# A change to a kernel

A Trainium2 kernel in raw Bass. Each change is traced through the code before it is run; then its result is given, and at the end why.

## The inputs

From the reference program:

~~~python
D_MODEL = 1024
BATCH = 1
SEQ = 256
DEPTH = 2
GRID_W = 64
CTX_LEN = 256
N_HEADS = 8
QK_NOPE = 64
QK_ROPE = 32
V_DIM = 64
Q_RANK = 384
KV_RANK = 256
QK_DIM = QK_NOPE + QK_ROPE
ROPE_BASE = 10000.0
Q_BLOCK = 128
CONV_WIDTH = 512
CONV_K = 3
FOURIER_GROUPS = 4
FOURIER_GROUP_CH = 128
FOURIER_WIDTH = FOURIER_GROUPS * FOURIER_GROUP_CH
N_EXPERTS = 32
TOP_K = 4
F_EXPERT = 256
F_SHARED = 256
ROUTED_SCALE = 2.5
N_BRANCHES = 3
EPS = 1e-6
KV_END = KV_RANK + QK_ROPE
Q_END = KV_END + Q_RANK
CB_END = Q_END + CONV_WIDTH
CC_END = CB_END + CONV_WIDTH
CX_END = CC_END + CONV_WIDTH
FOUR_END = CX_END + FOURIER_WIDTH
PROJ_WIDTH = FOUR_END + N_BRANCHES * D_MODEL
kernel_name = "hybrid_mla_conv_fourier_moe_dit"
_drawn_inputs = setup_inputs
def setup_inputs(seed: int = 0) -> dict:
    key = jax.random.key(seed)
    ks = jax.random.split(key, 29)
    f32 = jnp.float32
    def nrm(k, shape, scale):
        return jax.random.normal(k, shape, f32) * scale
    D, L = D_MODEL, DEPTH
    return {
        "x": nrm(ks[0], (BATCH, SEQ, D), 1.0),
        "c": nrm(ks[1], (BATCH, D), 1.0),
        "ctx": nrm(ks[2], (BATCH, CTX_LEN, D), 1.0),
        "c_ctx": nrm(ks[3], (D,), 1.0),
        "w_ada": nrm(ks[4], (L, D, 6 * D), 0.5 * D ** -0.5),
        "b_ada": nrm(ks[5], (L, 6 * D), 0.02),
        "g_pre_mix": 1.0 + nrm(ks[6], (L, D), 0.02),
        "g_post_mix": 1.0 + nrm(ks[7], (L, D), 0.02),
        "g_pre_ffn": 1.0 + nrm(ks[8], (L, D), 0.02),
        "g_post_ffn": 1.0 + nrm(ks[9], (L, D), 0.02),
        "w_in": nrm(ks[10], (L, D, PROJ_WIDTH), D ** -0.5),
        "b_gate": nrm(ks[11], (L, N_BRANCHES * D), 0.02),
        "g_q": 1.0 + nrm(ks[12], (L, Q_RANK), 0.02),
        "w_uq": nrm(ks[13], (L, Q_RANK, N_HEADS * QK_DIM), Q_RANK ** -0.5),
        "g_kv": 1.0 + nrm(ks[14], (L, KV_RANK), 0.02),
        "w_ukv": nrm(ks[15], (L, KV_RANK, N_HEADS * (QK_NOPE + V_DIM)), KV_RANK ** -0.5),
        "w_mla_out": nrm(ks[16], (L, N_HEADS * V_DIM, D), (N_HEADS * V_DIM) ** -0.5),
        "conv_w": nrm(ks[17], (L, CONV_K, CONV_WIDTH), CONV_K ** -0.5),
        "w_conv_out": nrm(ks[18], (L, CONV_WIDTH, D), CONV_WIDTH ** -0.5),
        "w_four_out": nrm(ks[19], (L, FOURIER_WIDTH, D), FOURIER_WIDTH ** -0.5),
        "w_out": nrm(ks[20], (L, D, D), D ** -0.5),
        "w_router": nrm(ks[21], (L, D, N_EXPERTS), D ** -0.5),
        "b_router": nrm(ks[22], (L, N_EXPERTS), 0.01),
        "w_gate_e": nrm(ks[23], (L, N_EXPERTS, D, F_EXPERT), D ** -0.5),
        "w_up_e": nrm(ks[24], (L, N_EXPERTS, D, F_EXPERT), D ** -0.5),
        "w_down_e": nrm(ks[25], (L, N_EXPERTS, F_EXPERT, D), F_EXPERT ** -0.5),
        "w_gate_s": nrm(ks[26], (L, D, F_SHARED), D ** -0.5),
        "w_up_s": nrm(ks[27], (L, D, F_SHARED), D ** -0.5),
        "w_down_s": nrm(ks[28], (L, F_SHARED, D), F_SHARED ** -0.5),
    }
def setup_inputs(seed=0):
    import zlib
    import numpy as np
    out = dict(_drawn_inputs(seed))
    spreads = {}
    factors = {'g_post_ffn': 4.169, 'b_gate': 3.202, 'g_q': 8.0, 'g_kv': 8.0}
    for name, (base, spread) in spreads.items():
        noise = np.random.default_rng([zlib.crc32(name.encode()), seed]).standard_normal(out[name].shape)
        drawn = base * np.exp(spread * noise) if base else spread * noise
        out[name] = __import__('jax').numpy.asarray(drawn.astype(out[name].dtype))
    for name, factor in factors.items():
        out[name] = (out[name] * factor).astype(out[name].dtype)
    return out
~~~

## The kernel

This version passes the check below. Parts that the changes do not touch are left out, as marked.

~~~python
import numpy as np
import concourse.bass as bass
from concourse import mybir
from concourse.alu_op_type import AluOpType as ALU
from contextlib import ExitStack
DM, DEPTH, GRID_W = 1024, 2, 64
H, NOPE, ROPE, VD = 8, 64, 32, 64
QK = NOPE + ROPE
QR, KVR = 384, 256
CONV = 512
FG, FC = 4, 128
NE, TOPK, FE = 32, 4, 256
ROUTED_SCALE, EPS = 2.5, 1e-6
ROPE_BASE = 10000.0
P = 128
KC = DM // P
NTILE = 4
SEQ = 256
# ... lines 19 to 22 left out
BANKS = 8
ATT_SCALE = QK ** -0.5
ACTIVE = [NTILE, 2]
# ... lines 26 to 38 left out
BY_TURNS = [0, 4, 1, 5, 2, 6, 3, 7]
IN_TILES = [(name, f) for name in "bcuf" for f in range(4)]
ABSENT = 65535
# ... lines 42 to 49 stand in the diff
    return [(h, s) for h0 in range(0, H, 2) for s in range(ACTIVE[l] // 2) for h in (h0, h0 + 1)]
def attention_steps(l):
    units = attention_units(l)
# ... lines 53 to 81 left out
def plan():
    g = Groups()
    alternate = lambda k: "act" if k % 2 else "dve"
    for l in range(DEPTH):
        act = ACTIVE[l]
        def add(owner, *key):
            g.add(owner, l, *key)
            for chunk in chunks_after(l, *key):
                g.add("act", "sum", *chunk)
        if l == 0:
            for a in range(3):
# ... lines 93 to 106 stand in the diff
        for c in range(3):
            add("act", "cqT", c)
        for t in range(NTILE):
# ... lines 110 to 119 left out
        for kind, u in attention_steps(l):
# ... lines 121 to 124 left out
            elif kind == "O":
# ... lines 126 to 155 left out
def hybrid_layers(nc, I, C, out):
    f32, f32r, u32 = mybir.dt.float32, mybir.dt.float32r, mybir.dt.uint32
    ACT, AX = mybir.ActivationFunctionType, mybir.AxisListType.X
    G = plan()
# ... lines 160 to 172 left out
    with ctx:
        xres = sb("xres", [P, NTILE, DM])
        hT, h_lo = sb_over("hT", [P, KC, NTILE * P], 0, [("h_lo", [P, KC, NTILE * P])])
# ... lines 176 to 186 left out
        ident = sb("ident", [P, P])
# ... lines 188 to 198 left out
        scaleT, shiftT = ([[part(KC * n).rearrange("p (s k) -> p s k", k=KC) for n in streams[l]] for l in range(DEPTH)]
# ... lines 200 to 215 left out
        bias = ranked.rearrange("p (l v k) -> p l v k", l=DEPTH, v=6)
# ... lines 217 to 258 left out
        xn = qkv[:, 4096:8192].rearrange("p (t d) -> p t d", t=NTILE)
# ... lines 260 to 264 left out
        cols = lambda a, b: route[:, a:b].rearrange("p (t e) -> p t e", e=NE)
# ... lines 266 to 315 left out
        psum_full = one("psum_full")
        emptied = {"act": one("emptied_by_act"), "dve": one("emptied_by_dve")}
# ... lines 318 to 335 left out
        xn_ready = by_layer("xn_ready")
# ... lines 337 to 347 left out
        x_updated = by_layer("x_updated")
# ... lines 349 to 368 left out
        picked_loaded = [[one(f"picked_loaded_{t}_{i}") for i in range(2)] for t in range(NTILE)]
        combined = one("combined")
        held_set, dve_step = one("held_set"), one("dve_step")
        def wait_full(eng, *key):
            eng.wait_ge(psum_full, G.at[key] + 1)
        def wait_emptied(eng, *key):
# ... lines 375 to 381 stand in the diff
        held_by, dmas = {}, {i: 0 for i in slot_loaded}
        covers = {i: (i, i + "b") for i in "0123"}
        def item(slot, reader, key, chunks, src, extra=None, half=False):
# ... lines 385 to 405 left out
        for l in range(DEPTH):
            at = lambda w, k0, k1: w.rearrange("(k p) n -> p k n", p=P)[:, :, k0:k1]
# ... lines 408 to 413 left out
            def in_item(slot, name, extra=None):
                n, c0, c1 = part_of[name]
                item(slot, ("psum", (l, name, n)), (l, name), KC, at_h(w_in, c0, c1), extra)
            if l == 0:
# ... lines 418 to 429 left out
                in_item("0", "b")
                chunk_item("2", 0, 11, 0)
                chunk_item("2b", 0, 11, 1)
                in_item("1", "c")
                item("3", ("psum", (0, "kvup", NTILE - 1, 1)), (0, "ukv"), 2, at(I["w_ukv"][0], 0, 1024), half=True)
                chunk_item("3b", 0, 7, 0)
                in_item("0", "u")
                chunk_item("2", 0, 6, 0)
                chunk_item("2b", 0, 6, 1)
                in_item("1", "f")
                item("0", ("psum", (0, "qup", last, 1)), (0, "uq"), 3, at(I["w_uq"][0], 0, 768))
# ... lines 441 to 444 left out
                chunk_item("1b", 0, 9, 1)
            else:
# ... lines 447 to 453 stand in the diff
                item("0", ("psum", (l, "qup", last, 1)), (l, "uq"), 3, at(I["w_uq"][l], 0, 768))
            branches = ["w_mla_out", "w_conv_out", "w_four_out"]
            def branch_item(b, j):
                item(("0", "0b")[j], ("psum", (l, "y", b, 4 * j + 3)), (l, "branch", b, j), 4,
                     at(I[branches[b]][l], 512 * j, 512 * j + 512), half=True)
            def gate_item(b, j, extra=None):
                c0 = FOUR_END + b * DM + 512 * j
                item(("1", "2")[j], ("psum", (l, "g", b, 4 * j + 3)), (l, "gate", b, j), KC, at_h(w_in, c0, c0 + 512), extra)
# ... lines 462 to 468 left out
            gate_item(0, 1, ("psum", (l, "O", *units[-1])))
# ... lines 470 to 479 left out
        def slot(*key):
            _, k, cols, _, n = stream[item_at[key]]
            return area[n][:, 0:k * cols].rearrange("p (k n) -> p k n", k=k)
        def slot_lo(*key):
            _, k, cols, _, n = stream[item_at[key]]
# ... lines 485 to 506 left out
        def wait_modulation(eng, l, n):
            if l == 0 and n == 1:
                wait_emptied(eng, "pick", 1)
            else:
                eng.wait_ge(cols_ready, 2 if l else 1)
# ... lines 512 to 517 left out
        def wait_acc(eng, l, t):
            first = NTILE * l
            eng.wait_ge(acc_full, first + (by_sum[l] + by_product[l]).index(t) + 1)
        def wait_combined(eng, l, t):
            if t in by_product[l]:
                wait_acc(eng, l, t)
            else:
                eng.wait_ge(combined, len(by_sum[0]) * l + by_sum[l].index(t) + 1)
# ... lines 526 to 605 left out
        def _(pool):
# ... lines 607 to 624 left out
            for l in range(DEPTH):
# ... lines 626 to 676 left out
                pool.wait_ge(h_stored, 16 * (NTILE * l + act))
# ... lines 678 to 687 left out
                def copied(count):
                    pool.wait_ge(now_ready[l], count)
# ... lines 690 to 719 left out
        def _(act_e):
# ... lines 721 to 735 left out
            for l in range(DEPTH):
                act = ACTIVE[l]
                n_tok = P * act
                def take_sums(*key):
                    for lc, c in chunks_after(l, *key):
# ... lines 741 to 745 left out
                        nc.scalar.activation(row, bank("sum", lc, c)[0:S, :], ACT.Copy).then_inc(emptied["act"], 1)
# ... lines 747 to 751 left out
                def root(c0, c1):
                    root_at(l, c0, c1)
# ... lines 754 to 759 left out
                for t in range(NTILE if l == 0 else 0):
                    act_e.wait_ge(x_loaded[t // 2], 16)
                    square(xres[:, t, :], t, DM)
                    root(t, t + 1)
                def modulate(n):
                    wait_modulation(act_e, l, n)
                    for k in range(4) if n == 1 else range(1, KC, 2):
                        wait_full(act_e, l, "h", n, k)
                        for s in range(2 if n == 1 else act // 2):
                            ins = nc.scalar.activation(hT[:, k, SEQ * s:SEQ * s + SEQ], bank(l, "h", n, k)[:, SEQ * s:SEQ * s + SEQ],
# ... lines 770 to 778 stand in the diff
                    if i < len(IN_TILES):
# ... lines 780 to 789 stand in the diff
                    wait_full(act_e, l, "q", t)
                    square(bank(l, "q", t)[:, 0:QR], 8 + t, QR)
# ... lines 792 to 799 stand in the diff
                            .then_inc(emptied["act"], 1)
                    split_in(i + 2)
                    take_sums(name, f)
                act_e.wait_ge(params_loaded[l], 16 * VECTORS)
                for c in range(3):
                    wait_full(act_e, l, "cqT", c)
                    nc.scalar.activation(cqT[:, c, 0:n_tok], bank(l, "cqT", c)[:, 0:n_tok], ACT.Identity,
                                         scale=gqk[:, 2 + c:3 + c]).then_inc(emptied["act"], 1)
                    take_sums("cqT", c)
                for t in range(NTILE):
                    for j in range(2):
# ... lines 811 to 813 left out
                        nc.scalar.activation(vtok[:, t, 4 * j:4 * j + 4, :], src[:, :, NOPE:], ACT.Copy).then_inc(emptied["act"], 1)
                        take_sums("kvup", t, j)
                n = 0
                for f in range(FG):
                    for s in range(act // 2):
                        wait_full(act_e, l, "four1", f, s)
                        nc.scalar.activation(four_ab[n], bank(l, "four1", f, s), ACT.Copy).then_inc(emptied["act"], 1)
# ... lines 821 to 823 left out
                for kind, u in attention_steps(l):
                    h, s = units[u]
                    if kind == "T":
                        wait_full(act_e, l, "qT", h)
                        nc.scalar.activation(headT[0:QK, h % 2, 0, 0:n_tok], bank(l, "qT", h)[0:QK, 0:n_tok],
                                             ACT.Copy).then_inc(emptied["act"], 1)
                    elif kind == "S":
                        keys = 512 if s == 0 else 256
                        for t in range(2):
# ... lines 833 to 836 left out
                            nc.scalar.activation(probs[:, u % 2, t, 0:keys], bank(l, "S", h, s, t)[:, 0:keys], ACT.Exp,
                                                 scale=ATT_SCALE, bias=nmax[:, c:c + 1],
                                                 accum_out=ssum[:, c:c + 1]).then_inc(emptied["act"], 1)
                    elif kind == "PT":
                        nk = 4 if s == 0 else 2
                        wait_full(act_e, l, "PT", h, s, 1)
                        nc.scalar.activation(probsT[:, u % 2, 0:nk, P:2 * P],
                                             bank(l, "PT", h, s, 1)[:, 0:P * nk].rearrange("p (k q) -> p k q", q=P),
                                             ACT.Copy).then_inc(emptied["act"], 1)
# ... lines 846 to 871 left out
                for b in range(3):
                    for dc in range(KC):
# ... lines 874 to 877 left out
                        nc.scalar.activation(tmp2[:, n % 2, 0:n_tok], bank(l, "g", b, dc)[:, 0:n_tok], ACT.Sigmoid,
                                             bias=bgate[:, b, dc:dc + 1]).then_inc(emptied["act"], 1)
# ... lines 880 to 883 left out
                def second_norm(t):
                    act_e.wait_ge(x_updated[l], t + 1)
# ... lines 886 to 898 left out
                for t in range(act):
                    if t >= 2:
                        act_e.wait_ge(x_updated[l], t - 1)
                    for j in range(2):
                        wait_full(act_e, l, "out", t, j)
                        square(bank(l, "out", t, j), 12 + 2 * t + j, 512)
                        nc.scalar.activation(rows[:, t % 2, 512 * j:512 * j + 512], bank(l, "out", t, j), ACT.Copy)\
                            .then_inc(emptied["act"], 1)
# ... lines 907 to 912 left out
                nc.scalar.activation(score_T[:, 0:n_tok], bank(l, "rt")[0:NE, 0:n_tok], ACT.Sigmoid).then_inc(emptied["act"], 1)
                for t in range(act):
                    for j in range(2):
                        wait_full(act_e, l, "hrow", t, j)
                        nc.scalar.activation(hrow[t][:, 512 * j:512 * j + 512], bank(l, "hrow", t, j), ACT.Copy)\
                            .then_inc(emptied["act"], 1)
                    wait_emptied(act_e, l, "hrow", t, 1)
                    act_e.dma_start(h_rows[l].rearrange("(t p) d -> t p d", p=P)[t], hrow[t]).then_inc(h_stored, 16)
                act_e.wait_ge(id_ready, NTILE * TOPK * l + 1)
# ... lines 922 to 930 left out
                for f in range(2):
# ... lines 932 to 935 left out
                    nc.scalar.activation(silu_s[:, f, 0:n_tok], bank(l, "sgu", f, 0)[:, 0:n_tok], ACT.Silu).then_inc(emptied["act"], 1)
# ... lines 937 to 976 left out
                else:
# ... lines 978 to 986 left out
                            silus((u - 1) % 4, b - (u < 1))
                            take_y((u - 2) % 4, b - (u < 2))
# ... lines 989 to 999 stand in the diff
                    root_at(l + 1, t, t + 1)
                    act_e.wait_ge(ssq_ready[l + 1], all_squares[l + 1])
                if l == 0:
                    add_square(0)
                    next_square(0)
                    add_square(1)
# ... lines 1006 to 1013 stand in the diff
        @block.tensor
        def _(pe):
            opened = [0]
            def group(*key):
                n = G.at[key]
                assert n == opened[0]
                opened[0] += 1
                if n >= BANKS:
                    owner, count = G.emptied_at[n - BANKS]
                    pe.wait_ge(emptied[owner], count)
                return bank(*key)
# ... lines 1025 to 1030 left out
            for l in range(DEPTH):
# ... lines 1032 to 1034 left out
                def ada(a):
# ... lines 1036 to 1041 left out
                    ins.then_inc(psum_full, 1)
                def pick(a):
                    chunk = stage[:, a, :]
                    dst = bank("pick", a // 2) if a % 2 else group("pick", a // 2)
                    wait_emptied(pe, "ada", a)
# ... lines 1047 to 1050 left out
                    if a % 2:
                        ins.then_inc(psum_full, 1)
                def sum_chunks(*key):
                    for lc, c in chunks_after(l, *key):
                        dst = group("sum", lc, c)
                        wait_summed(pe, ("ada", lc, c, 1))
                        S = 2 if lc == 0 or c < 4 else 1
                        chain(dst[0:S, :], [(ones_of(s, S), acc_of(lc, c, s)) for s in range(S)]).then_inc(psum_full, 1)
# ... lines 1059 to 1065 left out
                def transpose_late(n, tiles):
                    dst = []
                    for ks in (range(6), range(6, KC)):
                        for t in range(tiles - 1):
                            pe.wait_ge(xn_ready[l], NTILE + t + 1)
                            for k in ks:
                                if t == 0:
                                    dst.append(group(l, "h", n, k))
                                cols = xn[:, t, :].rearrange("p (q k) -> p k q", k=KC)[:, k, :]
                                nc.tensor.transpose(dst[k][:, tile(t)], cols, ident[:, :])
                    pe.wait_ge(xn_ready[l], NTILE + tiles)
                    for k in range(KC):
                        cols = xn[:, tiles - 1, :].rearrange("p (q k) -> p k q", k=KC)[:, k, :]
                        nc.tensor.transpose(dst[k][:, tile(tiles - 1)], cols, ident[:, :]).then_inc(psum_full, 1)
                def transpose_h(n, tiles):
                    for k in range(KC):
                        if l == 0 and k == 4:
                            ada(3)
                            pick(2)
                            pick(3)
                        dst = group(l, "h", n, k)
                        for t in range(tiles):
                            if k == 0:
                                pe.wait_ge(xn_ready[l], NTILE if l else t + 1)
                            cols = xn[:, t, :].rearrange("p (q k) -> p k q", k=KC)[:, k, :]
                            ins = nc.tensor.transpose(dst[:, tile(t)], cols, ident[:, :])
# ... lines 1092 to 1112 stand in the diff
                        if i == 0:
                            pe.wait_ge(h_lo_ready[l], k + 1)
                        hi, lo = in_hi(i)[:, k, :], in_lo(l, i)[:, k, :]
# ... lines 1116 to 1118 left out
                    ins.then_inc(psum_full, 1)
                    sum_chunks(name, f)
                pe.wait_ge(lat_ready, l + 1)
                for c in range(2):
                    dst = group(l, "ckvT", c)
                    for t in range(NTILE):
                        ins = nc.tensor.transpose(dst[:, tile(t)], kvlat[:, t, tile(c)], ident[:, :])
                    ins.then_inc(psum_full, 1)
                for c in range(3):
                    dst = group(l, "cqT", c)
                    for t in range(act):
                        ins = nc.tensor.transpose(dst[:, tile(t)], qlat[:, t, tile(c)], ident[:, :])
                    ins.then_inc(psum_full, 1)
                    sum_chunks("cqT", c)
                for t in range(NTILE):
                    for j in range(2):
# ... lines 1135 to 1137 left out
                        chain(dst, [(ckvT[:, c, tile(t)], w[:, c, 512 * j:512 * j + 512]) for c in range(2)]).then_inc(psum_full, 1)
                        sum_chunks("kvup", t, j)
                for t in range(act):
                    for j in range(2):
# ... lines 1142 to 1144 left out
                        chain(dst[:, 0:4 * QK], [(cqT[:, c, tile(t)], w[:, c, 4 * QK * j:4 * QK * (j + 1)]) for c in range(3)])\
                            .then_inc(psum_full, 1)
                pe.wait_ge(dft_loaded, 16 * (l + 1))
                for f in range(FG):
                    wait_emptied(pe, l, "f", f)
                    for s in range(act // 2):
# ... lines 1151 to 1154 left out
                        ins.then_inc(psum_full, 1)
                        sum_chunks("four1", f, s)
                for f in range(FG):
# ... lines 1158 to 1164 left out
                    ins.then_inc(psum_full, 1)
                wait_emptied(pe, l, "kvup", NTILE - 1, 1)
# ... lines 1167 to 1169 left out
                for kind, u in attention_steps(l):
                    h, s = units[u]
                    nk = 4 if s == 0 else 2
                    if kind == "T":
                        for name, rows_of_head, dim in (("kT", ktok, NTILE), ("qT", qtok, act)):
# ... lines 1175 to 1177 left out
                            ins.then_inc(psum_full, 1)
                    elif kind == "S":
# ... lines 1180 to 1182 left out
                        for t in range(2):
                            dst = group(l, "S", h, s, t)
                            nc.tensor.matmul(dst[:, 0:512 - k0], headT[0:QK, h % 2, 0, tile(2 * s + t)],
                                             headT[0:QK, h % 2, 1, k0:512], start=True, stop=True).then_inc(psum_full, 1)
                    elif kind == "PT":
                        for t in range(2):
# ... lines 1189 to 1192 left out
                            ins.then_inc(psum_full, 1)
                    else:
# ... lines 1195 to 1197 left out
                        for k in range(nk):
                            for i in range(2):
                                ins = nc.tensor.matmul(dst[i][VD * i:VD * i + VD, 0:SEQ], vtok[:, (NTILE - nk) + k, h - 1 + i, :],
                                                       probsT[:, i, k, :], start=k == 0, stop=k == nk - 1, skip_group_check=True)
                                if k == nk - 1:
                                    ins.then_inc(psum_full, 1)
# ... lines 1204 to 1206 left out
                for b in range(3):
                    for dc in range(KC):
# ... lines 1209 to 1216 left out
                        ins.then_inc(psum_full, 1)
# ... lines 1218 to 1401 left out
        def _(dve):
# ... lines 1403 to 1409 left out
            for l in range(DEPTH):
# ... lines 1411 to 1413 left out
                def mean_square(count, pieces, l=l):
                    all_counts[l]["ssq"] += count
                    dve.wait_ge(ssq_ready[l], all_counts[l]["ssq"])
                    for c0, c1, width in pieces:
                        ins = V.tensor_scalar(ssq[:, c0:c1], ssq[:, c0:c1], 1.0 / width, EPS, ALU.mult, ALU.add)
                    ins.then_inc(ms_ready[l], 1)
                def inverse_root(c0, c1, l=l):
                    all_counts[l]["root"] += 1
                    dve.wait_ge(root_ready[l], all_counts[l]["root"])
                    link(V.reciprocal(rstd[:, c0:c1], rstd[:, c0:c1]))
# ... lines 1424 to 1426 left out
                def normalise_x(t, l=l):
                    V.tensor_scalar(xn[:, t, :], xres[:, t, :], rstd[:, t:t + 1], None, ALU.mult).then_inc(xn_ready[l], 1)
# ... lines 1429 to 1431 left out
                def finish(lc, v, rows_, src):
# ... lines 1433 to 1438 left out
                    else:
                        n, scale = v // 3, v in (1, SCALE2)
# ... lines 1441 to 1447 left out
                def finish_pick(v):
                    wait_full(dve, "pick", v)
                    finish(0, v, slice(0, P), bank("pick", v)[:, 0:16].rearrange("p (k s) -> p s k", s=2)).then_inc(emptied["dve"], 1)
# ... lines 1451 to 1456 left out
                def stage_chunk(a):
                    wait_full(dve, "ada", a)
                    V.tensor_copy(stage[:, a, :], bank("ada", a)).then_inc(emptied["dve"], 1)
                def add_piece(lc, c, half):
                    w = wait_arrived(dve, "ada", lc, c, half)
# ... lines 1462 to 1466 left out
                    for k in range(4):
# ... lines 1468 to 1475 left out
                        else:
                            ins.then_inc(ada_summed, 1)
                            if half == 0:
                                wait_summed(dve, ("ada", lc, c, half))
# ... lines 1480 to 1492 left out
                def modulate(n):
                    wait_modulation(dve, l, n)
                    for k in range(4, KC) if n == 1 else range(0, KC, 2):
                        wait_full(dve, l, "h", n, k)
                        for s in range(2 if n == 1 else act // 2):
# ... lines 1498 to 1505 stand in the diff
                            add_piece(0, c, half)
                def split_in(i):
                    if i < len(IN_TILES):
                        w = in_columns(dve, l, i)
                        dve.wait_ge(w_hi_ready[l], i + 1)
                        V.tensor_tensor(in_lo(l, i), w, in_hi(i).bitcast(f32), ALU.subtract).then_inc(w_lo_ready[l], 1)
                wait_full(dve, l, "q", act - 1)
                for k in range(KC):
                    dve.wait_ge(h_hi_ready[l], k + 1)
                    V.tensor_tensor(h_lo[:, k, 0:n_tok], hT[:, k, 0:n_tok], h_hi[:, k, 0:n_tok].bitcast(f32), ALU.subtract)\
                        .then_inc(h_lo_ready[l], 1)
# ... lines 1517 to 1522 stand in the diff
                wait_emptied(dve, l, "q", act - 1)
                for t in range(NTILE):
# ... lines 1525 to 1533 left out
                V.tensor_tensor(t3, x2, cos, ALU.mult)
                V.tensor_copy(ropek[:, 2:4, :], kvlat[:, 2:4, KVR:KV_END])
                link(V.tensor_tensor(t4, x1, sin, ALU.mult))
# ... lines 1537 to 1542 stand in the diff
                        add_piece(0, *PIECE_AFTER[(name, f)])
                dve.wait_ge(params_loaded[l], 16 * VECTORS)
                for f in range(4):
                    wait_full(dve, l, "u", f)
                    split_in(10 + f)
                    wait_emptied(dve, l, "c", f)
                    V.tensor_tensor(cT[:, f, 0:n_tok], bank(l, "u", f)[:, 0:n_tok], cT[:, f, 0:n_tok], ALU.mult)\
                        .then_inc(emptied["dve"], 1)
                    wait_emptied(dve, l, "u", f)
                    inner = cT[:, f, 0:n_tok].rearrange("p (s n) -> p s n", n=SEQ)
                    y = tmp2[:, f % 2, 0:n_tok].rearrange("p (s n) -> p s n", n=SEQ)
                    link(V.tensor_scalar(y, inner, convw[:, 1, f:f + 1], None, ALU.mult))
                    link(V.scalar_tensor_tensor(y[:, :, 1:SEQ], inner[:, :, 0:SEQ - 1], convw[:, 0, f:f + 1],
                                                y[:, :, 1:SEQ], ALU.mult, ALU.add))
                    link(V.scalar_tensor_tensor(y[:, :, 0:SEQ - 1], inner[:, :, 1:SEQ], convw[:, 2, f:f + 1],
                                                y[:, :, 0:SEQ - 1], ALU.mult, ALU.add))
# ... lines 1559 to 1568 left out
                for c in range(2):
                    wait_full(dve, l, "ckvT", c)
                    V.tensor_scalar(ckvT[:, c, :], bank(l, "ckvT", c), gqk[:, c:c + 1], None, ALU.mult).then_inc(emptied["dve"], 1)
# ... lines 1572 to 1575 left out
                for t in range(act):
                    if l == 0 and t == 2:
                        add_piece(0, 8, 1)
                    for j in range(2):
                        wait_full(dve, l, "qup", t, j)
                        V.tensor_copy(qtok[:, t, 4 * j:4 * j + 4, :], bank(l, "qup", t, j)[:, 0:4 * QK].rearrange("p (h d) -> p h d", h=4))\
                            .then_inc(emptied["dve"], 1)
# ... lines 1583 to 1598 left out
                for f in range(FG):
# ... lines 1600 to 1602 left out
                    V.tensor_copy(fT[:, f, 0:n_tok], bank(l, "four2", f)[:, 0:n_tok]).then_inc(emptied["dve"], 1)
# ... lines 1604 to 1613 left out
                for kind, u in attention_steps(l):
                    h, s = units[u]
                    keys = 512 if s == 0 else 256
                    if kind == "T":
                        wait_full(dve, l, "kT", h)
                        V.tensor_copy(headT[0:QK, h % 2, 1, :], bank(l, "kT", h)[0:QK, :]).then_inc(emptied["dve"], 1)
# ... lines 1620 to 1627 left out
                    elif kind == "PT":
# ... lines 1629 to 1632 left out
                        V.tensor_copy(probsT[:, u % 2, 0:nk, 0:P],
                                      bank(l, "PT", h, s, 0)[:, 0:P * nk].rearrange("p (k q) -> p k q", q=P)).then_inc(emptied["dve"], 1)
                    else:
                        for h_ in (h - 1, h):
                            wait_full(dve, l, "O", h_, s)
                            half = slice(VD * (h_ % 2), VD * (h_ % 2) + VD)
                            V.tensor_copy(oT[half, h // 2, SEQ * s:SEQ * s + SEQ], bank(l, "O", h_, s)[half, 0:SEQ]).then_inc(emptied["dve"], 1)
# ... lines 1640 to 1725 left out
                def pick(dst, table):
# ... lines 1727 to 1780 left out
                V.tensor_copy(more_u[0:1, :], more_f[0:1, :]).then_inc(emptied["dve"], 1)
                def activate_shared(f):
                    wait_full(dve, l, "sgu", f, 1)
                    wait_emptied(dve, l, "sgu", f, 0)
                    V.tensor_tensor(act_s[:, f, 0:n_tok], bank(l, "sgu", f, 1)[:, 0:n_tok], silu_s[:, f, 0:n_tok], ALU.mult)\
                        .then_inc(emptied["dve"], 1)
# ... lines 1787 to 1789 left out
                V.tensor_copy(item_expert, bank(l, "items")[0:1, MAX_ITEMS:2 * MAX_ITEMS]).then_inc(emptied["dve"], 1)
# ... lines 1791 to 1867 left out
                for i, t in enumerate(by_product[l]):
                    for k in range(TOPK):
                        V.tensor_scalar(diag[i][k], ident[:, :], pick_w[:, t, k:k + 1], None, ALU.mult).then_inc(diag_ready, 1)
                def combine(t):
                    wait_acc(dve, l, t)
                    for k in range(TOPK):
                        dve.wait_ge(picked_loaded[t][k // 2], 16 * (l + 1))
                        ins = V.scalar_tensor_tensor(acc[:, t, :], picked[t][k // 2][:, k % 2, :], pick_w[:, t, k:k + 1],
                                                     acc[:, t, :] if k else acc_of_tile(t), ALU.mult, ALU.add)
# ... lines 1877 to 1890 stand in the diff
                add_experts(0)
                if l == 0:
# ... lines 1893 to 1903 stand in the diff
        "b_gate", "g_q", "w_uq", "g_kv", "w_ukv", "w_mla_out", "conv_w", "w_conv_out", "w_four_out", "w_out",
        "w_router", "b_router", "w_gate_e", "w_up_e", "w_down_e", "w_gate_s", "w_up_s", "w_down_s"]
def shape_tables():
    pos = np.arange(SEQ)
# ... lines 1908 to 1914 left out
    b = 2 * np.pi * (np.outer(pos, pos) % SEQ) / SEQ
    seq = (np.stack([np.cos(b), -np.sin(b)]) / np.sqrt(SEQ)).reshape(2, 2, P, SEQ).transpose(2, 0, 1, 3).reshape(P, 1024)
    return {"ident": np.eye(P, dtype=np.float32),
            "tri": np.concatenate([np.ones((P, P)), np.triu(np.ones((P, P)), 1)], axis=1).astype(np.float32),
            "pick_id": (TOPK * (P * np.arange(NTILE)[None, :, None] + np.arange(P)[:, None, None])
# ... lines 1920 to 1941 left out
    for group, into in (({n: inputs[n] for n in _INS}, I), (shape_tables(), C)):
# ... lines 1943 to 1950 left out
~~~

## The check

Each version is built for the chip and then run in the instruction-level simulator with its race detector on. The run must end, and the outputs must be finite and agree with the reference within bounds. A version can fail by a data race, a semaphore race, a deadlock, NaN or inf, wrong values, a read of memory that it has not written, or a refusal by the build. The simulator fills memory that was never written with NaN and refuses most reads of bytes that still belong to an earlier tile. The race detector takes semaphore waits and drains, with what follows from them, as order. Queue order serves between TensorE's matmuls and transposes, except in the row-tile case below; on another engine it does not order a compute instruction's write after an earlier compute instruction's read, whatever the distance. It also counts as data races, when nothing orders them, two engines on one PSUM bank and 32-partition quadrant, reads included; two matmuls from different row tiles of one tiling mode into one bank and quadrant; and two Pool instructions in which different Q7 cores both read or both write the same 16 partitions, the cores being counted from each operand's start partition. A wait on an engine's compute instruction covers its earlier compute instructions. Most reads of SBUF or PSUM bytes last written under another tensor's name are refused, padding included.

## Change 1, to the kernel above

~~~diff
--- before.py
+++ after.py
@@ -42,8 +42,10 @@
 class Groups:
     def __init__(self):
         self.at, self.count, self.emptied_at = {}, {"act": 0, "dve": 0}, []
+        self.shift, self.bank_at = 0, {}
     def add(self, owner, *key):
         self.at[key] = len(self.emptied_at)
+        self.bank_at[key] = (len(self.emptied_at) + self.shift) % BANKS
         self.count[owner] += 1
         self.emptied_at.append((owner, self.count[owner]))
 def attention_units(l):
@@ -93,14 +95,22 @@
                 g.add("dve", "ada", a)
                 if a == 1:
                     g.add("dve", "pick", 0)
-        for k in range(KC):
-            if l == 0 and k == 4:
-                g.add("dve", "ada", 3)
-                g.add("dve", "pick", 1)
-            g.add("act" if k < 4 else "dve", l, "h", 1, k)
-        for name, owner, count in (("kv", "act", NTILE), ("q", "act", act), ("b", "act", 4), ("c", "act", 4),
-                                   ("u", "dve", 4), ("f", "act", 4)):
-            for n in range(count):
+        if l == 0:
+            for k in range(KC):
+                if k == 4:
+                    g.add("dve", "ada", 3)
+                    g.add("dve", "pick", 1)
+                g.add("act" if k < 4 else "dve", l, "h", 1, k)
+            first = [("act", "kv", n) for n in range(NTILE)] + [("act", "q", n) for n in range(act)] + [("act", "b", n) for n in range(4)]
+        else:
+            g.shift = -len(g.emptied_at) % BANKS
+            by_half = [("act", "act", "dve", "dve")[j] for j in range(4)]
+            first = [(by_half[j], "hx", j) for j in range(4)] + [("act", "kv", n) for n in range(2)] + [("act", "q", n) for n in range(act)]
+            first += [(by_half[j], "hc", j) for j in range(4)] + [("act", "b", n) for n in range(4)] + [("act", "kv", n) for n in (2, 3)]
+        for owner, name, n in first:
+            add(owner, name, n)
+        for name, owner in (("c", "act"), ("u", "dve"), ("f", "act")):
+            for n in range(4):
                 add(owner, name, n)
         for c in range(2):
             add("dve", "ckvT", c)
@@ -375,7 +385,7 @@
             owner, n = G.emptied_at[G.at[key]]
             eng.wait_ge(emptied[owner], n)
         def bank(*key):
-            b = G.at[key] % BANKS
+            b = G.bank_at[key]
             return ps[:, 512 * b:512 * b + 512]
         stream = []
         item_at, last_reader, loads, before = {}, [], [], []
@@ -447,7 +457,7 @@
                 held_by.clear()
                 for slot_, name in (("0", "kv"), ("1", "q"), ("3", "b")):
                     in_item(slot_, name, ("moe", "01r3".index(slot_)))
-                in_item("2", "c", ("psum", (l, "h", 1, KC - 1)))
+                in_item("2", "c", ("psum", (l, "hc", 3)))
                 in_item("0", "u")
                 in_item("1", "f")
                 item("3", ("psum", (l, "kvup", NTILE - 1, 1)), (l, "ukv"), 2, at(I["w_ukv"][l], 0, 1024), half=True)
@@ -770,9 +780,25 @@
                                                        ACT.Identity, scale=scaleT[l][n - 1][:, s, k:k + 1],
                                                        bias=shiftT[l][n - 1][:, s, k:k + 1])
                         ins.then_inc(emptied["act"], 1)
-                modulate(1)
-                wait_emptied(act_e, l, "h", 1, 3)
-                wait_emptied(act_e, l, "h", 1, KC - 1)
+                def modulate_half(name, s):
+                    wait_modulation(act_e, l, 1)
+                    for j in range(2):
+                        wait_full(act_e, l, name, j)
+                        for i in range(2):
+                            k = 2 * j + i
+                            ins = nc.scalar.activation(hT[:, k, SEQ * s:SEQ * s + SEQ], bank(l, name, j)[:, SEQ * i:SEQ * i + SEQ],
+                                                       ACT.Identity, scale=scaleT[l][0][:, s, k:k + 1], bias=shiftT[l][0][:, s, k:k + 1])
+                        ins.then_inc(emptied["act"], 1)
+                if l == 0:
+                    modulate(1)
+                    wait_emptied(act_e, l, "h", 1, 3)
+                    wait_emptied(act_e, l, "h", 1, KC - 1)
+                else:
+                    modulate_half("hx", 0)
+                    next_square(2)
+                    next_square(3)
+                    wait_emptied(act_e, l, "hx", 1)
+                    wait_emptied(act_e, l, "hx", 3)
                 for k in range(KC):
                     nc.scalar.activation(h_hi[:, k, 0:n_tok], hT[:, k, 0:n_tok], ACT.Copy).then_inc(h_hi_ready[l], 1)
                 def split_in(i):
@@ -780,10 +806,12 @@
                         if i >= 2:
                             wait_full(act_e, l, *IN_TILES[i - 2])
                         nc.scalar.activation(in_hi(i), in_columns(act_e, l, i), ACT.Copy).then_inc(w_hi_ready[l], 1)
-                for t in range(NTILE):
+                def take_kv(t):
                     wait_full(act_e, l, "kv", t)
                     square(bank(l, "kv", t)[:, 0:KVR], 4 + t, KVR)
                     nc.scalar.activation(kvlat[:, t, :], bank(l, "kv", t)[:, 0:KV_END], ACT.Copy).then_inc(emptied["act"], 1)
+                for t in range(act):
+                    take_kv(t)
                 for t in range(act):
                     if t == act - 1:
                         split_in(0)
@@ -792,8 +820,15 @@
                     nc.scalar.activation(qlat[:, t, :], bank(l, "q", t)[:, 0:QR], ACT.Copy).then_inc(emptied["act"], 1)
                     take_sums("q", t)
                 split_in(1)
-                root(4, 8 + act)
+                if l == 0:
+                    root(4, 8 + act)
+                else:
+                    modulate_half("hc", 1)
                 for i, (name, f) in enumerate(IN_TILES):
+                    if l and i == 4:
+                        take_kv(2)
+                        take_kv(3)
+                        root(4, 8 + act)
                     if name != "u":
                         wait_full(act_e, l, name, f)
                         nc.scalar.activation({"b": bT, "c": cT, "f": fT}[name][:, f, 0:n_tok], bank(l, name, f)[:, 0:n_tok], ACT.Copy)\
@@ -989,11 +1024,11 @@
                     silus(3, last)
                 take_y(2, last)
                 take_y(3, last)
-                def add_square(t):
+                def add_square(t, l=l):
                     wait_combined(act_e, l, t)
                     square_at(l, acc_of_tile(t) if t in by_product[l] else acc[:, t, :], t, DM, late_junk)
                     root_at(l, t, t + 1)
-                def next_square(t):
+                def next_square(t, l=l, act=act):
                     act_e.wait_ge(x_updated[l], act + t + 1)
                     act_e.wait_ge(ssq_ready[l], all_squares[l])
                     square_at(l + 1, xres[:, t, :], t, DM, late_junk)
@@ -1006,8 +1041,6 @@
                     add_square(2)
                     next_square(1)
                     add_square(3)
-                    next_square(2)
-                    next_square(3)
                 else:
                     add_square(0)
                     add_square(1)
@@ -1092,21 +1125,45 @@
                         ins.then_inc(psum_full, 1)
                 if l == 0:
                     pe.wait_ge(consts_loaded, 80)
-                transpose_h(1, NTILE)
-                for t in range(NTILE):
+                def transpose_half(name, t0):
+                    pe.wait_ge(xn_ready[l], t0 + 2)
+                    for j in range(4):
+                        dst = group(l, name, j)
+                        for i in range(2):
+                            for t in range(2):
+                                cols = xn[:, t0 + t, :].rearrange("p (q k) -> p k q", k=KC)[:, 2 * j + i, :]
+                                ins = nc.tensor.transpose(dst[:, SEQ * i + P * t:SEQ * i + P * t + P], cols, ident[:, :])
+                        ins.then_inc(psum_full, 1)
+                def kv(t):
                     dst = group(l, "kv", t)
                     w = arrived(l, "kv")
                     for i, k in enumerate(BY_TURNS):
-                        if t == 0:
+                        if l and t % 2 == 0:
+                            wait_emptied(pe, l, "hc" if t else "hx", k // 2)
+                        elif t == 0:
                             wait_emptied(pe, l, "h", 1, k)
                         ins = nc.tensor.matmul(dst[:, 0:KV_END], hT[:, k, tile(t)], w[:, k, :], start=i == 0, stop=i == KC - 1)
                     ins.then_inc(psum_full, 1)
+                if l == 0:
+                    transpose_h(1, NTILE)
+                else:
+                    transpose_half("hx", 0)
+                    pe.wait_ge(combined, 2)
+                for t in range(act):
+                    kv(t)
+                if l:
+                    pe.wait_ge(x_updated[0], 2 * NTILE)
                 for t in range(act):
                     dst = group(l, "q", t)
                     w = arrived(l, "q")
                     chain(dst[:, 0:QR], [(hT[:, k, tile(t)], w[:, k, :]) for k in range(KC)]).then_inc(psum_full, 1)
                     sum_chunks("q", t)
+                if l:
+                    transpose_half("hc", 2)
                 for i, (name, f) in enumerate(IN_TILES):
+                    if l and i == 4:
+                        kv(2)
+                        kv(3)
                     dst = group(l, name, f)
                     pe.wait_ge(w_lo_ready[l], i + 1)
                     for k in range(KC):
@@ -1498,8 +1555,22 @@
                             ins = V.tensor_scalar(hT[:, k, SEQ * s:SEQ * s + SEQ], bank(l, "h", n, k)[:, SEQ * s:SEQ * s + SEQ],
                                                   scaleT[l][n - 1][:, s, k:k + 1], shiftT[l][n - 1][:, s, k:k + 1], ALU.mult, ALU.add)
                         ins.then_inc(emptied["dve"], 1)
-                modulate(1)
-                if l == 0:
+                def modulate_half(name, s):
+                    wait_modulation(dve, l, 1)
+                    for j in (2, 3):
+                        wait_full(dve, l, name, j)
+                        for i in range(2):
+                            k = 2 * j + i
+                            ins = V.tensor_scalar(hT[:, k, SEQ * s:SEQ * s + SEQ], bank(l, name, j)[:, SEQ * i:SEQ * i + SEQ],
+                                                  scaleT[l][0][:, s, k:k + 1], shiftT[l][0][:, s, k:k + 1], ALU.mult, ALU.add)
+                        ins.then_inc(emptied["dve"], 1)
+                if l:
+                    modulate_half("hx", 0)
+                    add_experts(3)
+                    next_norm(2)
+                    next_norm(3)
+                else:
+                    modulate(1)
                     dve.wait_ge(consts_loaded, 80)
                     for c in (4, 5):
                         for half in range(2):
@@ -1517,6 +1588,11 @@
                     if k == 0:
                         split_in(0)
                 split_in(1)
+                if l:
+                    modulate_half("hc", 1)
+                    for f in range(4):
+                        wait_full(dve, l, "b", f)
+                        split_in(f + 2)
                 mean_square(NTILE + act, [(4, 8, KVR), (8, 8 + act, QR)])
                 inverse_root(4, 8 + act)
                 wait_emptied(dve, l, "kv", NTILE - 1)
@@ -1537,6 +1613,8 @@
                 V.tensor_tensor(ropek[:, 0:2, 0:16], t1, t2, ALU.subtract)
                 link(V.tensor_tensor(ropek[:, 0:2, 16:32], t3, t4, ALU.add))
                 for i, (name, f) in enumerate(IN_TILES[:8]):
+                    if l and i < 4:
+                        continue
                     wait_full(dve, l, name, f)
                     split_in(i + 2)
                     if l == 0 and (name, f) in PIECE_AFTER:
@@ -1877,14 +1955,14 @@
                         if k < TOPK - 1:
                             link(ins)
                     ins.then_inc(combined, 1)
-                def add_experts(t):
-                    mean_square(1, [(t, t + 1, DM)])
-                    inverse_root(t, t + 1)
+                def add_experts(t, l=l):
+                    mean_square(1, [(t, t + 1, DM)], l)
+                    inverse_root(t, t + 1, l)
                     wait_combined(dve, l, t)
                     link(V.scalar_tensor_tensor(acc[:, t, :], acc_of_tile(t) if t in by_product[l] else acc[:, t, :],
                                                 rstd[:, t:t + 1], Grow[:, 1, t // 2, :], ALU.mult, ALU.mult))
                     V.tensor_tensor(xres[:, t, :], xres[:, t, :], acc[:, t, :], ALU.add).then_inc(x_updated[l], 1)
-                def next_norm(t):
+                def next_norm(t, l=l):
                     invert_norm(t, l + 1)
                     normalise_x(t, l + 1)
                 combine(0)
@@ -1893,11 +1971,8 @@
                     combine(2)
                     next_norm(0)
                     add_experts(1)
+                    next_norm(1)
                     add_experts(2)
-                    next_norm(1)
-                    add_experts(3)
-                    next_norm(2)
-                    next_norm(3)
                 else:
                     add_experts(1)
 _INS = ["x", "c", "ctx", "c_ctx", "w_ada", "b_ada", "g_pre_mix", "g_post_mix", "g_pre_ffn", "g_post_ffn", "w_in",
~~~

### Trace

1. The hunks in order.
   - `Groups` gains `shift` and `bank_at`. `bank_at` is `(index + shift) % 8`.
   - `plan()` keeps the old opening order for l=0. For l=1 it sets the shift and orders `hx` 0-3, `kv` 0-1, `q` 0-1, `hc` 0-3, `b` 0-3, `kv` 2-3, then `c`, `u`, `f`.
   - `bank()` reads `bank_at`.
   - The load of `c` into slot "2" is keyed on `(l, "hc", 3)`.
   - ACT gains `modulate_half`, `take_kv`, and late calls of `next_square(2)` and `next_square(3)` in l=1.
   - `add_square` and `next_square` bind `l` (and `act`). The layer 0 tail on ACT loses `next_square(2)` and `next_square(3)`.
   - PE gains `transpose_half`, `kv(t)`, and waits on `combined` and `x_updated[0]`.
   - DVE gains `modulate_half`, then `add_experts(3)`, `next_norm(2)` and `next_norm(3)` in l=1, and takes `b` early.
   - `add_experts` and `next_norm` bind `l`. The layer 0 tail on DVE is reordered.

2. Does the PE opening order match the plan for l=1? PE runs `transpose_half("hx", 0)` (4 groups), `kv(0)`, `kv(1)`, `q` 0-1, `transpose_half("hc", 2)` (4 groups), then `b` 0-3. At i == 4 it runs `kv(2)`, `kv(3)`, and then `c`, `u`, `f`. The plan lists the same sequence. The owners also agree: `by_half` gives j=0,1 to act and j=2,3 to dve, as the two `modulate_half` functions take them. `assert n == opened[0]` holds on the printed lines.

3. Does the shift break the bank reuse wait? `group` waits on the emptying of group n-8. With a constant shift, n-8 has the same bank, so the ninth group of l=1 onwards is covered.
   - The first eight take banks 0-7: `hx` 0-3, `kv` 4-5, `q` 6-7. Group n-8 of layer 0 may have had another bank.
   - The extra waits are `xn_ready[1] >= 2` before `hx`, `combined >= 2` before `kv`, and `x_updated[0] >= 8` before `q`.
   - These fit accumulators of tiles 0 to 3 lying two banks each in order. The lines of `acc_of_tile` are left out, so that placement is unconfirmed; nothing printed contradicts it.

4. Are the new operands legal? `hx` j holds two 256-column halves, 512 fp32 in all, which is one 2 KiB bank. Per the Trainium skill's PSUM page, one TensorE output must fit a bank; each transpose writes 128 columns at `SEQ * i + P * t`, at most 384 to 511. `modulate_half` reads `SEQ * i` to `SEQ * i + 256`, the same k = 2j + i. Shapes agree.

5. Closures: `next_square(2)` is called in the l=1 iteration before its redefinition there, so it is the layer 0 function with l=0 and act=4. It waits `x_updated[0] >= 4 + 2 + 1 = 7`, which `add_experts(2)` supplies. `add_experts(3)` binds l=0 and passes it to `mean_square` and `inverse_root`. The bindings are sound.

6. Now the layer 0 tail, by engine. The ACT calls, read across the printed lines and the hunk, are `add_square(0)`, `next_square(0)`, `add_square(1)`, `add_square(2)`, `next_square(1)`, `add_square(3)`. The DVE calls before the change were `add_experts(0)`, `combine(2)`, `next_norm(0)`, `add_experts(1)`, `add_experts(2)`, `next_norm(1)`, `add_experts(3)`, and so on. That is the same alternation as ACT. After the change DVE runs `add_experts(1)`, `next_norm(1)`, `add_experts(2)`. The ACT order of `add_square(2)` and `next_square(1)` is unchanged. Can both proceed?

7. The handshake of one norm is as follows.
   - ACT squares and feeds `ssq_ready`.
   - DVE's `mean_square` does `dve.wait_ge(ssq_ready[l], ...)`, scales, and does `then_inc(ms_ready[l], 1)`.
   - ACT's `root_at` takes the root of the column that `mean_square` rewrote.
   - DVE's `inverse_root` does `dve.wait_ge(root_ready[l], ...)`.

   The body of `root_at` is left out. It is the ACT consumer between `ms_ready` and `root_ready`, and it must have the mean square of its column before it can deliver a right root.

8. By hand, numbering only this tail.
   - Tile 0: `add_square(0)` meets `add_experts(0)`, and `next_square(0)` meets `next_norm(0)`.
   - Tile 1: `add_square(1)` meets `add_experts(1)`. DVE raises `x_updated[0]` to 6.
   - ACT enters `add_square(2)`. `combine(2)` has already run on DVE, so `wait_combined` passes. The square of tile 2 is issued. `root_at(0, 2, 3)` then needs the third `ms_ready[0]` increment of the tail, and the only source of it is `mean_square(1, [(2, 3, DM)], 0)` in `add_experts(2)`.
   - DVE stands in `next_norm(1)`, before `add_experts(2)`. `invert_norm(1, 1)` needs layer 1's sum of squares of tile 1.
   - That sum is produced by `square_at(l + 1, xres[:, t, :], t, DM, late_junk)` in `next_square(1)`, which ACT issues after `root_at(0, 2, 3)`.

9. Could a queue pass the blocked instruction? The Trainium skill's PSUM page says the ScalarE and VectorE queues are strict FIFO, so neither a later square nor a later `mean_square` overtakes. Could an earlier count satisfy the wait? `ms_ready` is per layer and each `mean_square` adds one to it. The layer 0 contributions before this point belong to earlier norms, and `next_norm` adds to `ms_ready[1]`. The next square likewise raises `ssq_ready[1]`, not `ssq_ready[0]`. Nothing else supplies either. ACT waits for DVE and DVE waits for ACT.

10. The removed tail calls, for completeness: `add_square(3)` would wait in its root for `add_experts(3)`, which DVE runs after `modulate_half("hx", 0)`. PE fills `hx` 2 and 3 without ACT, given `xn_ready[1] >= 2`, so that link alone would close. It is not reached, because `xn_ready[1] = 2` comes from `next_norm(1)`, already stuck.

11. Weighing: the aliasing of `late_junk` and `Grow` in l=1 rests on lines left out and lies after the stall. The circular wait in step 8 occurs on every schedule in the layer 0 tail, before any l=1 group opens. One unseen link is `root_at` waiting on `ms_ready`, which the handshake requires. The forecast is a hang with ACT at the root of tile 2 and DVE at the mean square of `next_norm(1)`.

Verdict before the run: it deadlocks (chance of passing: 4 in 100).

### Result

The version deadlocked.

~~~text
DeadlockException: Deadlock detected!
simulate(): machine quiescent with 11 timeline(s) still parked — deadlock:
  Core 0: DVE waits for ACT, ACT waits for DVE.
  The program has branches, so an instruction said to be still to come may never run.
  Core 0: DVE is stuck at I-11088 (TensorScalarPtr, kernel.py:1475): ssq_ready_1 (Sem164) is 1 and must be >= 2. ACT I-2657 (Activation, kernel.py:740) would add 1, but comes 2 instructions after I-2653, where ACT is stuck; 16 more instructions would add to it.
  Core 0: ACT is stuck at I-2653 (Activation, kernel.py:745): ms_ready_0 (Sem165) is 15 and must be >= 16. DVE I-11094 (TensorScalarPtr, kernel.py:1475) would add 1, but comes 3 instructions after I-11088, where DVE is stuck; 1 more instruction would add to it.
  Core 0: PL is stuck at I-1119 (DMACopy, kernel.py:650): x_updated_0 (Sem198) is 6 and must be >= 8. DVE I-11101 (TensorTensor, kernel.py:1964) would add 1, but comes 7 instructions after I-11088, where DVE is stuck; 1 more instruction would add to it.
  Core
~~~

## Trying a fix

Step 8 holds: ACT is parked in the root of `add_square(2)` (`ms_ready_0` 15 of 16) and DVE in the mean square of `next_norm(1)` (`ssq_ready_1` 1 of 2). Each supplier stands behind the other. ACT must follow the new DVE order, which releases tile 1 early.

~~~diff
--- before.py
+++ after.py
@@ -1039,6 +1039,6 @@
                     next_square(0)
                     add_square(1)
+                    next_square(1)
                     add_square(2)
-                    next_square(1)
                     add_square(3)
                 else:
~~~

`next_square(1)` needs `x_updated[0] >= 6`, which `add_experts(1)` supplies, so both engines take tile 1's norm before `add_square(2)` meets `add_experts(2)`. `add_square(3)` closes later through `hx` and `add_experts(3)`. The adjacent squares of tiles 2 and 3 are ordered through `ms_ready`. The remaining risk is what the stall hid: left-out placements of `late_junk`, `Grow` and the accumulators, now used while layer 1 begins. A pass is somewhat more likely than a failure. Chance of passing: 57 in 100.

The patched version passed the check.

The run confirms that the swap on ACT removes the wait in both directions, and that nothing the stall hid fails in the simulated schedule; it was not run on a chip. The patch cures the fault and keeps the change's DVE order. It gives up only the square of tile 2 issued on ACT before `next_square(1)`. The l=1 branch of the tail already agrees: both engines take tiles 0 and 1 in order. The left-out placements behind the forecast's risk stay unseen.

## Why change 1 failed

The rule that decides the case is from the Trainium skill's PSUM page: ScalarE and VectorE queues are strict FIFO, so neither engine can pass its blocked instruction. Before the change both tails added tile 2 before taking the next norm of tile 1, and that shared order protected them.

A chip would hang as well, though that is not run.

The trace in hindsight. The forecast before the run was right, and for the right cause. Step 8 decided it, with step 9 excluding any overtaking or stray increment.

The body of `root_at` was left out in step 7; the message settles that ACT waits there on `ms_ready_0`. Step 10's claim that the wait of `add_square(3)` on the late `add_experts(3)` would close is borne out, since the patched version keeps `add_square(3)` in the layer 0 tail and passes. Step 3's placement of the accumulators still rests on left-out lines. The failing run stopped before layer 1 could test it; the pass of the patched version supports it, and the bank and ordering arguments of steps 2 to 5, for the schedule simulated.

To carry over. When a change reorders one side of a two-engine handshake, write both engines' call sequences side by side. Check that no wait's producer is queued behind a wait on the other engine that, directly or through further engines, needs an instruction queued behind the first wait. A producer behind a wait that can be met otherwise is harmless, as `add_square(3)` and `add_experts(3)` show.
